# A change to a kernel

A Trainium2 kernel in raw Bass. Each change is traced through the code before it is run; then its result is given, and at the end why.

## The inputs

From the reference program:

~~~python
D_MODEL = 1024
BATCH = 1
SEQ = 512
DEPTH = 1
CTX_LEN = 256
GRID_W = 64
D_MIX = D_MODEL
HEAD_DIM = 64
ATT_HEADS = 8
ATT_KV_HEADS = 2
GQA_GROUP = ATT_HEADS // ATT_KV_HEADS
D_ATT = ATT_HEADS * HEAD_DIM
D_ATT_KV = ATT_KV_HEADS * HEAD_DIM
ATT_SCALE = HEAD_DIM ** -0.5
ROPE_THETA = 10000.0
ROPE_PAIRS = HEAD_DIM // 4
Q_BLOCK = 128
RWKV_HEADS = 8
RWKV_HEAD = 64
D_RWKV = RWKV_HEADS * RWKV_HEAD
D_DECAY_LORA = 64
D_AAA_LORA = 64
D_GATE_LORA = 128
D_RWKV_IN = 3 * D_RWKV + D_DECAY_LORA + D_AAA_LORA + D_GATE_LORA
D_IN = D_ATT + 2 * D_ATT_KV + D_RWKV_IN
ATT_CUTS = (D_ATT, D_ATT + D_ATT_KV, D_ATT + 2 * D_ATT_KV)
RWKV_CUTS = (D_RWKV, 2 * D_RWKV, 3 * D_RWKV, 3 * D_RWKV + D_DECAY_LORA,
             3 * D_RWKV + D_DECAY_LORA + D_AAA_LORA)
N_EXPERTS = 16
CAPACITY_FACTOR = 2
D_EXPERT = D_MODEL
N_MOD = 6
LN_EPS = 1e-5
RMS_EPS = 1e-6
GN_EPS = 64e-5
L2_EPS = 1e-12
ALPHA = (2.0 * DEPTH) ** 0.25
BETA = (8.0 * DEPTH) ** -0.25
DEPTH_2 = 2
N_HEADS_DIL = 6
def setup_inputs(seed=0):
    out = dict(first_inputs(seed))
    for name, value in second_inputs(seed + 1).items():
        if name != "x":
            out[name + "_2"] = value
    return out
def setup_inputs(seed=0):
    import zlib
    import numpy as np
    out = dict(_drawn_inputs(seed))
    spreads = {}
    factors = {'q_gain': 8.0,
     'k_gain': 8.0,
     'decay_up': 8.0,
     'lnx_g': 4.031,
     'lnx_b': 8.0,
     'diff_subln_gain_2': 4.851}
    for name, (base, spread) in spreads.items():
        noise = np.random.default_rng([zlib.crc32(name.encode()), seed]).standard_normal(out[name].shape)
        drawn = base * np.exp(spread * noise) if base else spread * noise
        out[name] = __import__('jax').numpy.asarray(drawn.astype(out[name].dtype))
    for name, factor in factors.items():
        out[name] = (out[name] * factor).astype(out[name].dtype)
    return out
~~~

## The kernel

This version passes the check below. Parts that the changes do not touch are left out, as marked.

~~~python
from contextlib import ExitStack
import math
import numpy as np
import concourse.bass as bass
from concourse import mybir
F32 = mybir.dt.float32
F32R = mybir.dt.float32r
ALU = mybir.AluOpType
ACT = mybir.ActivationFunctionType
AX = mybir.AxisListType
P = 128
D = 1024
KD = D // P
T, TC = 512, 256
NT, NTC = T // P, TC // P
NTA = NT + NTC
NALL = T + TC
# ... lines 18 to 26 left out
SLOT = 4096
RING = 4
NEG = -1.0e30
def constants():
    t = np.arange(P)
    ident = np.eye(P, dtype=np.float32)
# ... lines 33 to 62 left out
    mult = np.zeros(rel.shape)
# ... lines 64 to 69 left out
    bias = np.concatenate([dil, dif])
# ... lines 71 to 78 left out
    def past(self, *key):
        lane, n = self.known.get(key, ("pe", 0))
        assert not self.final or key in self.known, key
        return self.sems[lane], n
class Lane:
    def __init__(self, name, engine, sem, marks):
        self.name, self.engine, self.sem, self.marks = name, engine, sem, marks
        self.wait_ge = engine.wait_ge
        self.n = 0
    def did(self, ins, *key):
        self.n += 1
        if key:
            self.marks.now[key] = (self.name, self.n)
    def name_last(self, *key):
        self.marks.now[key] = (self.name, self.n)
    def own(self):
        return self.sem, self.n
def build(nc, a, out, known, final, upto, debug):
    ctx = ExitStack()
    marks = Marks(known, final)
    with ctx:
# ... lines 100 to 105 left out
        arena = ctx.enter_context(nc.sbuf_tensor("arena", [P, ARENA - RING_WORDS], F32))
# ... lines 107 to 115 left out
        banks = ctx.enter_context(nc.psum_tensor("banks", [P, 8, 512], F32))
        used = [0]
# ... lines 118 to 147 left out
        ring_full = [sem(f"ring_full{i}") for i in range(RING + 4)]
        small_in = [sem(f"small_in{i}") for i in range(40)]
        stored = sem("stored")
        past = marks.past
        V, S, TE, G = nc.vector, nc.scalar, nc.tensor, nc.gpsimd
        views = {"final_x": None}
        def program(l_):
            me = l_
            n_loads, smalls, stages = [0], {}, []
# ... lines 157 to 184 left out
            def hold_stream(after):
                if me.name == "sp":
                    for e in ("pe", "act", "dve", "pool"):
                        me.wait_ge(*past("end", after, e))
            def small(key, pairs, after=None, when=()):
                smalls[key] = (small_in[len(smalls)], 16 * len(pairs))
                if me.name == "sp":
                    for k in when:
                        me.wait_ge(*past(*k))
                    if after:
                        for e in ("pe", "act", "dve", "pool"):
                            me.wait_ge(*past("end", after, e))
                    for dst, src in pairs:
                        me.engine.dma_start(dst, src).then_inc(smalls[key][0], 16)
            def stage(name, fence=True, **fns):
                if me.name == "sp":
                    stages.append(name)
                    return
                fn = fns.get(me.name)
                if fn is not None:
                    if stages and fence:
                        for other in ("pe", "act", "dve", "pool"):
                            me.wait_ge(*past("end", stages[-1], other))
                    fn(me)
                me.name_last("end", name, me.name)
                stages.append(name)
            def split(l, name, v, unit, depth):
                x_, lo, hi, n = unit
                if l is act:
                    if n is not None:
                        l.wait_ge(ring_full[n[0] % RING], n[1])
                    if v >= depth:
                        l.wait_ge(*past(name, "used", v - depth))
                    l.did(S.activation(hi, x_, ACT.Copy).then_inc(l.sem, 1), name, "hi", v)
                else:
                    l.wait_ge(*past(name, "hi", v))
                    l.did(V.tensor_tensor(lo, x_, hi, ALU.subtract).then_inc(l.sem, 1), name, "lo", v)
# ... lines 222 to 226 left out
            def products(name, groups, act_extra=None, dve_extra=None, pool_fn=None, units=(), depth=2, fence=True, before=None, presplit=0, begun=None):
# ... lines 228 to 231 left out
                def f_pe(l):
                    for i, g in enumerate(groups):
                        if i >= 8:
                            l.wait_ge(*past(name, "read", i - 8))
# ... lines 236 to 238 left out
                        for n in g.get("loads", ()):
                            l.wait_ge(ring_full[n[0] % RING], n[1])
                        for k in g.get("have", ()):
                            l.wait_ge(*smalls[k])
# ... lines 243 to 255 left out
                        l.did(ins.then_inc(l.sem, 1), name, "made", i)
# ... lines 257 to 262 left out
                def reader(who):
                    def f(l):
# ... lines 265 to 267 left out
                        for i, g in enumerate(groups):
# ... lines 269 to 271 left out
                            if g.get("first", (None,))[0] == who:
                                l.wait_ge(*past(name, "made", i))
                                g["first"][1](l, banks[:, i % 8, :])
                            if g["by"] == who:
                                l.wait_ge(*past(name, "made", i))
# ... lines 277 to 292 left out
            def copy_out(dst, view=lambda b: b):
                def read(l, bank):
                    if l is act:
                        l.did(S.activation(dst, view(bank), ACT.Copy).then_inc(l.sem, 1))
                    else:
                        l.did(V.tensor_copy(dst, view(bank)).then_inc(l.sem, 1))
# ... lines 299 to 304 left out
            ident = keep.take(P)
            ones = keep.take(P)
            mixT_at = keep.at
# ... lines 308 to 311 left out
            modcol = keep.take(48, 2)
# ... lines 313 to 315 left out
            def norm_stage(name, src, dst, tiles, need, affine=None, into=None):
# ... lines 317 to 320 left out
                def f_dve(l):
                    for k in need:
                        l.wait_ge(*smalls[k])
# ... lines 324 to 334 left out
                    for i in range(tiles):
                        l.did(V.tensor_scalar(dst(i), src(i), mv[:, i, 0:1], rs[:, i:i + 1], ALU.subtract, ALU.mult).then_inc(l.sem, 1))
                    if affine:
                        g, b = affine
                        l.wait_ge(*l.own())
                        for i in range(tiles):
                            l.did(V.tensor_tensor(dst(i), dst(i), g, ALU.mult).then_inc(l.sem, 1), name, "gained", i)
# ... lines 342 to 344 left out
                def f_pool(l):
                    if affine:
                        for i in range(tiles):
                            l.wait_ge(*past(name, "gained", i))
                            l.did(G.tensor_tensor(dst(i), dst(i), affine[1], ALU.add).then_inc(l.sem, 1))
                stage(name, dve=f_dve, act=f_act, pool=f_pool)
            m = base.branch()
            hT = m.take(KD, NALL)
            cols = m.take(64)
            xc = m.take(NTA, D)
            xn = m.take(NTA, D)
# ... lines 356 to 362 left out
            rows = m.take(P)
# ... lines 364 to 382 left out
            def silu_c(l):
                l.did(V.reduce_sum(sel, ident.rearrange("p (a b) -> p b a", b=32), axis=AX.X).then_inc(l.sem, 1))
# ... lines 385 to 403 left out
            class Mods:
# ... lines 405 to 407 left out
                def pe(self, l):
                    for i in range(len(self.slots) + 1):
                        if i < len(self.slots):
                            self.rows(l, i)
                        if i >= 1:
                            self.spread(l, i - 1)
                def rows(self, l, i):
                    n, (ld, w) = self.slots[i]
                    l.wait_ge(ring_full[ld[0] % RING], ld[1])
                    if i >= 4:
                        l.wait_ge(*past(self.name, "part", i - 4))
# ... lines 419 to 422 left out
                    l.did(ins.then_inc(l.sem, 1), self.name, "rows", i)
                    l.name_last("freed", ld[0])
                def spread(self, l, i):
                    n, (ld, w) = self.slots[i]
                    l.wait_ge(*past(self.name, "part", i))
                    if i >= 4:
                        l.wait_ge(*past(self.name, "out", i - 4))
                    part = self.part[:, i % 4, :]
                    if n // 2 in (2, 5):
                        for j in range(4):
                            TE.matmul(banks[:, 4 + i % 4, j * P:(j + 1) * P],
                                      ident[0:48, 4 * n + j:4 * n + j + 1].to_broadcast([48, P]), self.brow[0:48, :],
                                      start=(j == 0), stop=False, skip_group_check=True)
                        ins = TE.matmul(banks[:, 4 + i % 4, :], self.wide, part, start=False, stop=True, skip_group_check=True)
                    else:
                        for j in range(4):
                            cut = pairs_of(part, j) if n // 2 in (3, 4) else part[:, j * P:(j + 1) * P]
                            ins = TE.matmul(banks[:, 4 + i % 4, 2 * j:2 * j + 2], cut, sel[:, 0:2], start=True, stop=True)
                    l.did(ins.then_inc(l.sem, 1), self.name, "spread", i)
                def act(self, l):
                    for i in range(len(self.slots) + 1):
                        if i and self.slots[i - 1][0] == 10:
                            l.wait_ge(*past("roped"))
                        if i < len(self.slots):
                            l.wait_ge(*past(self.name, "rows", i))
                            if i >= 4:
                                l.wait_ge(*past(self.name, "spread", i - 4))
                            l.did(S.activation(self.part[:, i % 4, :], banks[:, i % 4, :], ACT.Copy).then_inc(l.sem, 1),
                                  self.name, "part", i)
                        if i >= 1:
                            self.settle(l, i - 1)
                def settle(self, l, i):
# ... lines 455 to 457 left out
                    if n // 2 in (2, 5):
                        dst = (gt1 if n // 2 == 2 else gt2)[:, n % 2 * 512:n % 2 * 512 + 512]
                        l.did(S.activation(dst, bank, ACT.Copy).then_inc(l.sem, 1), self.name, "out", i)
                    else:
                        for j in range(4):
                            l.did(S.activation(modcol[:, 4 * n + j, :], bank[:, 2 * j:2 * j + 2], ACT.Identity,
                                               bias=bcol[:, 4 * n + j:4 * n + j + 1]).then_inc(l.sem, 1), self.name, "out", i)
            norm_stage("norm1", lambda i: xc[:, i, :], lambda i: xn[:, i, :], NTA, ["x"])
            mods = Mods("mods1", list(enumerate(first_mods)), *front_mod)
            def mods_pe(l):
                for e in ("dve", "pool"):
                    l.wait_ge(*past("end", "c_T", e))
                mods.pe(l)
            stage("mods1", fence=False, pe=mods_pe, act=mods.act)
            def transpose_groups(src, dst_of, n_tiles, tile0, nk, col=None, width=P):
                gs = []
                for k in range(nk):
                    def read(l, bank, k=k):
                        v = bank[:, 0:n_tiles * P]
                        if col is None:
                            if l is act:
                                l.did(S.activation(dst_of(k), v, ACT.Copy).then_inc(l.sem, 1))
                            else:
                                l.did(V.tensor_copy(dst_of(k), v).then_inc(l.sem, 1))
                        else:
                            sc, sh = col(k)
                            if l is act:
                                l.did(S.activation(dst_of(k), v, ACT.Identity, bias=sh, scale=sc).then_inc(l.sem, 1))
                            else:
                                l.did(V.tensor_scalar(dst_of(k), v, sc, sh, ALU.mult, ALU.add).then_inc(l.sem, 1))
                    gs.append({"by": halves(k), "read": read, "mms": [
                        ("t", (lambda b, i=i: b[:, i * P:(i + 1) * P]), src(tile0 + i)[:, k * P:(k + 1) * P], ident)
                        for i in range(n_tiles)]})
                return gs
            m = base.branch()
            w_in_hT = m.at
            hT = m.take(KD, NALL)
            m.take(64)
            sft = m.take(NRW, NALL)
            qkv = m.take(NT, 768)
            kvc = m.take(NTC, 256)
            after_proj = m.branch()
            pb = m.take(2, 772)
            tmp = m.take(2, NALL)
            m.take(2 * NRW)
            m.take(P)
            def pad_zero(l):
                for i in range(2):
                    for c in (0, 513, 514, 771):
                        l.did(G.memset(pb[:, i, c:c + 1], 0.0).then_inc(l.sem, 1))
            def cols_read(l, bank):
                l.did(V.tensor_copy(cols[:, 0:34], bank[:, 0:34]).then_inc(l.sem, 1))
                l.wait_ge(*l.own())
# ... lines 511 to 523 stand in the diff
            gain2 = gt2[:, 0:2 * HD]
            rope = shaped(gt2[:, 2 * HD:2 * HD + NT * 64], (NT, 64))
            small("qk", [(gain2[:, 0:HD], a["q_gain"].to_broadcast([P, HD])), (gain2[:, HD:2 * HD], a["k_gain"].to_broadcast([P, HD])),
                         (rope, a["k_rope"]), (brow2[0:48, :], brows)], after="norm1")
            ws.append(stream(w_in[:, :, 4 * 512:5 * 512], (KD, 512)))
            later_mods = [(n, stream_mod(n)) for n in range(4, 8)]
            in_mix_r, in_hT_r = parts_of("mix_r", mixT_at, KD * T), parts_of("in_hT_r", w_in_hT, KD * NALL)
            m.at += -m.at % 8
            in_r = parts_of("in_r", m.at, KD * TC + 4096)
            ctx_hi = in_r(m.at, KD, TC)
            m.take(KD, TC)
            hi_at = m.at
            m.take(2, 2048)
# ... lines 537 to 547 stand in the diff
                o, at_, u = c0 % 512, (n[0] % RING) * SLOT, len(units)
                hi = in_r(hi_at + (u % 2) * 2048, KD, width)
                lo = ring_r(at_, KD, 512)[:, :, o:o + width]
                units.append((region(at_, KD, 512)[:, :, o:o + width], lo, hi, n))
                return u, hi, lo, n
            for c0 in (0, 256, 512):
                u, hi, lo, n = unit(c0, 256)
                for t in range(NTA if c0 == 512 else NT):
                    dst = qkv[:, t, c0:c0 + 256] if t < NT else kvc[:, t - NT, :]
# ... lines 557 to 563 stand in the diff
                    def read(l, bank, j=j, t0=t0, t1=t1, o=o):
                        if j >= 2 and t0 == 0:
                            l.wait_ge(*past("shifted", j - 2))
                        l.did(S.activation(pb[:, j % 2, t0 + o:t1 + o], bank[:, 0:t1 - t0], ACT.Copy).then_inc(l.sem, 1),
                              "projected", j, t0)
                    groups.append({"loads": [n], "unit": u, "by": "act", "read": read,
                                   "mms": three(lambda b, n=t1 - t0: b[:, 0:n], [
                                       ((hi[:, k, :], lo[:, k, :]), h_parts(k, t0, t1)) for k in range(KD)])})
                groups[-1]["then"] = lambda l, j=j: shift(l, j)
            def shift(l, j):
                l.wait_ge(*past("projected", j, T))
                p, tt = pb[:, j % 2, :], tmp[:, j % 2, :]
                for t0, t1, o in ((0, T, 1), (T, NALL, 3)):
                    l.did(V.tensor_tensor(tt[:, t0:t1], p[:, t0 + o - 1:t1 + o - 1], p[:, t0 + o + 1:t1 + o + 1], ALU.add).then_inc(l.sem, 1))
                l.wait_ge(*l.own())
                l.did(V.tensor_scalar(tt, tt, hmu[:, j:j + 1], None, ALU.mult).then_inc(l.sem, 1))
                l.wait_ge(*l.own())
# ... lines 581 to 587 stand in the diff
                N = len(steps)
                units = [(pairs[p][e], t) for p, t in steps for e in range(2)]
                sbs, pt, st = bufs
                NB = len(sbs)
                sb = lambda u: sbs[u % NB]
                cs = lambda u: st[:, u % NB, :]
                nset = 2 if lam is not None else 1
                full = width(0) == width(NT - 1)
                n_key = [width(t) // P for t in range(NT)]
                groups = lambda k: range((2 * n_key[steps[k][1]] + 3) // 4)
                tiles = lambda k: [(v, j) for v in range(2) for j in range(n_key[steps[k][1]])]
                def sbank(u, s):
                    if nset == 1 and not full:
                        return u % 4
                    return (u % 2) * 2 + s
                tb_of, cnt = {}, 0
                for k in range(N):
                    for g in groups(k):
                        tb_of[k, g] = (4 + cnt % 3, cnt)
                        cnt += 1
                by_cnt = {c: kg for kg, (_, c) in tb_of.items()}
                def sc_view(u, s, w):
                    if w > 512:
                        return banks[:, sbank(u, 0):sbank(u, 0) + 2, :].rearrange("p a b -> p (a b)")[:, 0:w]
                    return banks[:, sbank(u, s), 0:w]
                def f_pe(l):
                    for k in need:
                        l.wait_ge(*smalls[k])
                    def scores(k, which=(0, 1)):
                        def free(u):
                            if u >= ahead:
                                l.wait_ge(*past(name, "max" if bias is not None else "E", u - ahead))
# ... lines 620 to 622 left out
                        both = [[(sc_view(u, s, width(units[u][1]))[:, c:c + n], q, kk)
                                 for s, pieces in enumerate(score(*units[u])) for q, kk, c, n in pieces]
# ... lines 625 to 635 left out
                                l.did(ins.then_inc(l.sem, 1), name, "S", 2 * k + v)
                    def turn(k):
                        for v in range(2):
                            l.wait_ge(*past(name, "P", 2 * k + v))
                        for g in groups(k):
                            b, c = tb_of[k, g]
                            if c >= 3:
                                l.wait_ge(*past(name, "T", *by_cnt[c - 3]))
                            for m, (v, j) in enumerate(tiles(k)[4 * g:4 * g + 4]):
                                ins = TE.transpose(banks[:, b, m * P:(m + 1) * P], sb(2 * k + v)[:, j * P:(j + 1) * P], ident)
                            l.did(ins.then_inc(l.sem, 1), name, "turned", k, g)
                    def values(k):
# ... lines 648 to 650 left out
                        for g in groups(k):
# ... lines 652 to 659 left out
                    ahead = 4 if nset == 1 and not full else 2
# ... lines 661 to 663 left out
                    for k in range(N + 2):
# ... lines 665 to 669 left out
                        elif ahead == 4:
                            if 1 <= k < N - 1:
                                scores(k + 1)
                        elif 1 <= k < N:
                            scores(k)
                        if bias is None and 1 <= k <= N:
                            turn(k - 1)
                        if k >= 2:
                            values(k - 2)
                        if bias is not None and 1 <= k <= N:
                            turn(k - 1)
                def f_dve(l):
# ... lines 682 to 689 left out
                    def finish(u):
                        c, w = cs(u), width(units[u][1])
# ... lines 692 to 696 left out
                                                         op0=ALU.mult, op1=ALU.add).then_inc(l.sem, 1), name, "P", u)
                        else:
                            l.did(V.tensor_scalar(p1, p1, c[:, 4:5], None, ALU.mult).then_inc(l.sem, 1), name, "P", u)
                    lag = 3 if nset == 2 else 2
                    if bias is None:
                        for k in range(N + 1):
# ... lines 703 to 707 left out
                            if k < N:
                                for u in (2 * k, 2 * k + 1):
                                    l.wait_ge(*past(name, "S", u))
                                    if u >= NB:
                                        l.wait_ge(*past(name, "turned", (u - NB) // 2, groups((u - NB) // 2)[-1]))
# ... lines 713 to 715 left out
                    for u in range(2 * N + lag):
                        if u < 2 * N:
# ... lines 718 to 720 left out
                            if u >= NB:
                                k = (u - NB) // 2
                                l.wait_ge(*past(name, "turned", k, groups(k)[-1]))
# ... lines 724 to 739 left out
                def f_act(l):
# ... lines 741 to 749 left out
                    def normal(u):
                        p1 = sb(u)[:, 0:width(units[u][1])]
                        l.wait_ge(*past(name, "R", u))
                        l.did(S.activation(p1, p1, ACT.Copy, scale=cs(u)[:, 4:5]).then_inc(l.sem, 1), name, "N", u)
                    def evac(k):
                        for g in groups(k):
                            l.wait_ge(*past(name, "turned", k, g))
# ... lines 757 to 760 left out
                                               banks[:, tb_of[k, g][0], 0:m * P], ACT.Copy).then_inc(l.sem, 1), name, "T", k, g)
                    def out_(k):
                        p, t = steps[k]
                        if t == NT - 1:
                            l.wait_ge(*past(name, "pv", k))
                            for to, rows in dst(pairs[p]):
                                l.did(S.activation(to, banks[rows, 7, :], ACT.Copy).then_inc(l.sem, 1), name, "out", p)
# ... lines 768 to 793 left out
            def part_two():
# ... lines 795 to 813 left out
                def qk_dve(l):
# ... lines 815 to 837 left out
                    l.wait_ge(*smalls["qk"])
# ... lines 839 to 847 left out
                    for t in range(NT):
                        v = qkv[:, t, 0:640].rearrange("p (h x y e) -> p h x y e", h=10, x=2, y=2)
                        t1, t2 = v[:, :, :, 0, :], v[:, :, :, 1, :]
# ... lines 851 to 853 left out
                        l.did(V.tensor_tensor(r1, t1, cs, ALU.mult).then_inc(l.sem, 1))
                        l.did(V.tensor_tensor(r2, t2, sn, ALU.mult).then_inc(l.sem, 1))
                        l.did(V.tensor_tensor(r3, t2, cs, ALU.mult).then_inc(l.sem, 1))
                        l.did(V.tensor_tensor(r4, t1, sn, ALU.mult).then_inc(l.sem, 1))
                        l.wait_ge(*l.own())
                        l.did(V.tensor_tensor(t1, r1, r2, ALU.subtract).then_inc(l.sem, 1))
# ... lines 860 to 866 left out
                def qk_pe(l):
                    l.wait_ge(*smalls["qk"])
# ... lines 869 to 876 left out
                for p in range(4):
                    def read(l, bank, p=p):
                        if l is act:
                            l.did(S.activation(qT[:, p, :], bank, ACT.Copy, scale=HD ** -0.5).then_inc(l.sem, 1))
                        else:
                            l.did(V.tensor_scalar(qT[:, p, :], bank, HD ** -0.5, None, ALU.mult).then_inc(l.sem, 1))
# ... lines 883 to 903 left out
            def part_three():
# ... lines 905 to 1013 left out
                def th_act(l, n, d):
                    nm = f"rk{n}"
                    l.wait_ge(*past(nm, "in", d))
                    for j in range(4):
                        c = 4 * d + j
                        l.did(S.activation(BK(n, d, 0)[:, j, :], banks[:, 3, j * P:(j + 1) * P], ACT.Tanh, bias=halfa[:, c:c + 1],
                                           scale=0.5).then_inc(l.sem, 1), nm, "th", d)
# ... lines 1021 to 1094 left out
                        l.did(ins.then_inc(l.sem, 1), ro, "turned", t)
# ... lines 1096 to 1229 left out
                def step(n):
                    nm, nx, co, sq_, before = f"rk{n}", f"rk{n + 1}", f"core{n}", f"seq{n}", f"seq{n - 1}"
                    more = n < NTA - 1
                    has_y = lambda m, d: order[d][m] < NT
                    def step_pe(l):
# ... lines 1235 to 1324 left out
                        def turn(d):
                            if d:
                                l.wait_ge(*past(co, "BKt", 0))
                            for c in range(2):
                                for q2 in range(2):
                                    for e in range(2):
                                        ins = TE.transpose(banks[:, 4 + c, (2 * q2 + e) * P:(2 * q2 + e + 1) * P],
                                                           BK(n, d, e)[:, 2 * c + q2, :], ident)
                            l.did(ins.then_inc(l.sem, 1), co, "turned", d)
# ... lines 1334 to 1424 left out
                    def step_act(l):
# ... lines 1426 to 1434 left out
                        def whole(d):
# ... lines 1436 to 1520 left out
                    def step_dve(l):
# ... lines 1522 to 1533 left out
                        def turned(i, d):
# ... lines 1535 to 1685 left out
            def part_four():
# ... lines 1687 to 1700 left out
                small("ln1", [(xr, a["x"][0].rearrange("(t p) n -> p t n", p=P)),
                              (g1, a["ln1_g"].to_broadcast([P, D])), (b1, a["ln1_b"].to_broadcast([P, D])),
                              (rw.rearrange("p (b j) e -> p b (j e)", j=2), a["router_w"][0].rearrange("(b p j) e -> p b (j e)", p=P, j=2)), (slots, a["k_slots"])],
                      after="rwkv5")
# ... lines 1705 to 1722 left out
                def out_pe(l):
# ... lines 1724 to 1736 left out
                            l.did(ins.then_inc(l.sem, 1), wt, "made", t, hf)
# ... lines 1738 to 1742 left out
                    def turn(t):
                        l.wait_ge(*past(wt, "xh", t))
                        for hf in range(2):
                            for i in range(4):
                                k = 4 * hf + i
                                ins = TE.transpose(banks[:, 2 * t + hf, i * P:(i + 1) * P], pairs_of(xh[:, t, :], k), ident)
                            l.did(ins.then_inc(l.sem, 1), wt, "turned", t, hf)
# ... lines 1750 to 1947 left out
                def ex_pe(l):
                    def gather(i):
                        k, part = i % 8, i // 8
                        cols, bank = ((slice(0, 256), banks[:, k, 0:256]), (slice(256, 512), banks[:, 4 + k % 4, 0:256]),
# ... lines 1952 to 2018 left out
                            l.did(ins.then_inc(l.sem, 1), ex, "turned", q, hf)
# ... lines 2020 to 2069 left out
                def xin_read(l, i):
                    k, part = i % 8, i // 8
# ... lines 2072 to 2194 left out
            def part_five():
                x = region(base.at, NT, D)
                hT_at = base.at + 4 * D
                hT = region(hT_at, KD, T)
# ... lines 2199 to 2256 left out
                        l.did(ins.then_inc(l.sem, 1), name, "turned", t, hf)
                def between(name, coef, key, last=False, done=None, ahead=None):
# ... lines 2259 to 2274 left out
                                                   ACT.Copy).then_inc(l.sem, 1), name, "hi", t, hf)
# ... lines 2276 to 2281 left out
                                l.did(S.activation(hi, w_, ACT.Copy).then_inc(l.sem, 1), nxt, "hi", 0)
# ... lines 2283 to 2303 left out
                    def f_dve(l):
# ... lines 2305 to 2312 left out
                        def scale(t):
# ... lines 2314 to 2318 left out
                        def evac(t):
                            for hf in range(2):
                                l.wait_ge(*past(name, "hi", t, hf))
                                ks, ts = slice(4 * hf, 4 * hf + 4), slice(t * P, (t + 1) * P)
                                l.did(V.tensor_tensor(hT_lo[:, ks, ts], four(banks[:, 2 * t + hf, :]), hT_hi[:, ks, ts],
                                                      ALU.subtract).then_inc(l.sem, 1), name, "lo", t)
# ... lines 2325 to 2356 left out
                        l.did(G.tensor_tensor(lo, w_, hi, ALU.subtract).then_inc(l.sem, 1), nxt, "lo", 0)
                    stage(name, fence=done is None, act=f_act, dve=f_dve, pe=f_pe, pool=f_pool if ahead else None)
                def opening(ahead):
# ... lines 2360 to 2392 left out
                                                   ACT.Copy).then_inc(l.sem, 1), name, "hi", t, hf)
# ... lines 2394 to 2404 left out
                        l.did(S.activation(w_hi, w_, ACT.Copy).then_inc(l.sem, 1), nxt, "hi", 0)
# ... lines 2406 to 2414 left out
                    def f_dve(l):
# ... lines 2416 to 2437 left out
                        def scale(t):
# ... lines 2439 to 2443 left out
                        def evac(t):
                            for hf in range(2):
                                l.wait_ge(*past(name, "hi", t, hf))
                                ks, ts = slice(4 * hf, 4 * hf + 4), slice(t * P, (t + 1) * P)
                                l.did(V.tensor_tensor(hT_lo[:, ks, ts], four(banks[:, 2 * t + hf, :]), hT_hi[:, ks, ts],
                                                      ALU.subtract).then_inc(l.sem, 1), name, "lo", t)
# ... lines 2450 to 2470 left out
                        l.did(V.tensor_tensor(w_lo, w_, w_hi, ALU.subtract).then_inc(l.sem, 1), nxt, "lo", 0)
# ... lines 2472 to 2479 left out
                def ffn(l_, f_, early, behind, hooks=None):
# ... lines 2481 to 2501 left out
                    gs, units = [], []
                    n, w = stream_many([((KD, 256), src(wg, 0)), ((KD, 256), src(wu, 0))])
                    for f in range(2):
# ... lines 2505 to 2508 left out
                        def read(l, bank, f=f):
                            l.did(S.activation(hid[:, f, :], bank, ACT.Silu).then_inc(l.sem, 1), nm, "silu", f)
# ... lines 2511 to 2540 left out
                    def operand(v, name):
                        e, at_ = v % 2, raw_at[v % 4]
# ... lines 2543 to 2546 left out
                        if name == "S12":
                            at_ = sums_at[e]
                            return region(at_, KD, P), parts(at_, KD, P), parts(at_ + 1024, KD, P)
                        at_ = gt_at + 1024 * e
# ... lines 2551 to 2583 left out
                        l.did(S.activation(dparts[d][0], diff[d], ACT.Copy).then_inc(l.sem, 1), sx, "hi", d)
# ... lines 2585 to 2588 left out
                        l.did(V.tensor_tensor(dparts[d][1], diff[d], dparts[d][0], ALU.subtract).then_inc(l.sem, 1), sx, "lo", d)
# ... lines 2590 to 2613 left out
                    def hi_act(l, v, name):
# ... lines 2615 to 2621 left out
                        x_, lo, hi = operand(v, name)
                        l.did(S.activation(hi, x_, ACT.Copy).then_inc(l.sem, 1), sx, "hi", v, name)
                    def lo_dve(l, v, name):
# ... lines 2625 to 2629 left out
                        x_, lo, hi = operand(v, name)
                        l.did(V.tensor_tensor(lo, x_, hi, ALU.subtract).then_inc(l.sem, 1), sx, "lo", v, name)
# ... lines 2632 to 2637 left out
                    whole = (region(raw_at[0], KD, 256), ring_r(raw_at[0], KD, 256), parts(t_at[2], KD, 256))
# ... lines 2639 to 2687 left out
                    for u in range(pairs):
                        n, _ = downs[u // 2]
                        at_ = (n[0] % RING) * SLOT + (u % 2) * 2 * D
# ... lines 2691 to 2698 left out
                    def s_pe(l):
# ... lines 2700 to 2709 left out
                        for v in range(1, NU):
                            for p in (1, 5, 7, 6, 2, 3, 4) if v > 1 else (1, 7, 6, 5, 2, 3, 4):
# ... lines 2712 to 2725 left out
                                _, a_lo, a_hi = operand(v, name)
# ... lines 2727 to 2732 left out
                                l.did(ins.then_inc(l.sem, 1), sx, "P", p, v)
# ... lines 2734 to 2770 left out
                    def s_dve(l):
# ... lines 2772 to 2779 left out
                        def product(v):
                            if v % 2:
                                l.wait_ge(*past(sx, "silu768", v - 1))
                                l.wait_ge(*past(sx, "C21", v))
                                l.did(V.tensor_tensor(tail768(v), c3, tail768(v), ALU.mult).then_inc(l.sem, 1), sx, "hid", v)
                            if ("dve", v) in hooks:
                                hooks["dve", v](l)
# ... lines 2787 to 2829 left out
                    def down_pe(l):
                        def tile(u, t):
                            _, w_lo, w_hi, n = w_units[u]
                            for c in range(2):
                                f, ts = 2 * u + c, slice(t * P, (t + 1) * P)
                                for hf in range(2):
                                    ns = slice(hf * 512, (hf + 1) * 512)
                                    h_hi, h_lo = h_his[u][:, c, ts], hid_lo[:, f, ts]
# ... lines 2838 to 2842 left out
                        def used(u):
# ... lines 2844 to 2869 left out
                def mixer(l_, early, behind):
# ... lines 2871 to 2886 left out
                    units, unit_of = [], {}
                    for u, (c0, width) in enumerate(unit_cols):
                        n = ws[c0 // 512][0]
                        o, at_ = c0 % 512, (n[0] % RING) * SLOT
# ... lines 2891 to 2899 left out
                    for c0 in sorted(list(fm) + list(tm)):
                        n, w = ws[c0 // 512]
                        u, lo, hi = unit_of[c0]
                        if c0 in fm:
                            i = fm[c0]
                            hi, lo = (ap[:, :, 0:P] for ap in (hi, lo))
                            def read(l, bank, i=i):
                                if 10 <= i < 13:
                                    if l is act:
                                        l.did(S.activation(qk[:, i, :], bank, ACT.Copy, scale=HD ** -0.5).then_inc(l.sem, 1))
                                    else:
                                        l.did(V.tensor_scalar(qk[:, i, :], bank, HD ** -0.5, None, ALU.mult).then_inc(l.sem, 1))
                                else:
                                    copy_out(qk[:, i, :])(l, bank)
# ... lines 2914 to 2938 left out
                    attention(nm + "dil", ((0, 1), (2, 3), (4, 5)), width, s_dil, lambda h, j: vt[:, j, h * HD:(h + 1) * HD],
                              lambda pair: [(mixT[:, pair[0] // 2, :], slice(0, P))], HD ** -0.5,
                              ([region(extra + i * T, T) for i in range(6)], pt, stats[:, 64:112].rearrange("p (a b) -> p a b", b=8)),
                              bias=lambda h, t: b_dil[h][:, 384 - P * t:T], need=(nm + "bias",))
# ... lines 2943 to 2948 left out
                    attention(nm + "dif", ((0, 1), (2, 3)), width, s_dif, lambda h, j: vt[:, j, 384 + h * HD:384 + (h + 1) * HD],
# ... lines 2950 to 2952 left out
                              bias=lambda h, t: b_dif[:, h, 384 - P * t:T], lam=lam[:, 4 + l_:5 + l_], need=(nm + "bias2",))
# ... lines 2954 to 3111 left out
                            l.did(ins.then_inc(l.sem, 1), on, "used", u)
# ... lines 3113 to 3207 left out
~~~

## The check

Each version is built for the chip and then run in the instruction-level simulator with its race detector on. The run must end, and the outputs must be finite and agree with the reference within bounds. A version can fail by a data race, a semaphore race, a deadlock, NaN or inf, wrong values, a read of memory that it has not written, or a refusal by the build. The simulator fills memory that was never written with NaN and refuses most reads of bytes that still belong to an earlier tile.

## Change 1, to the kernel above

~~~diff
--- before.py
+++ after.py
@@ -511,13 +511,6 @@
                 l.did(V.tensor_scalar(omu, cols[:, 0:NRW], -1.0, 1.0, ALU.mult, ALU.add).then_inc(l.sem, 1))
                 l.did(V.tensor_scalar(hmu, cols[:, 0:NRW], 0.5, None, ALU.mult).then_inc(l.sem, 1))
                 l.wait_ge(*l.own())
-            products("h_T",
-                     transpose_groups(lambda i: xn[:, i, :], lambda k: hT[:, k, 0:T], NT, 0, KD,
-                                      lambda k: (modcol[:, 8 + k, 0:1], modcol[:, k, 0:1])) +
-                     transpose_groups(lambda i: xn[:, i, :], lambda k: hT[:, k, T:NALL], NTC, NT, KD,
-                                      lambda k: (modcol[:, 8 + k, 1:2], modcol[:, k, 1:2])) +
-                     [{"have": ("cols",), "by": "dve", "read": cols_read,
-                       "mms": [("t", lambda b: b[:, 0:34], rows[0:34, :], ident[0:34, 0:34])]}], pool_fn=pad_zero)
             w_in = a["w_in"][0].rearrange("(k p) n -> p k n", p=P)
             ws = [stream(w_in[:, :, s * 512:(s + 1) * 512], (KD, 512)) for s in range(4)]
             brow2 = stats[:, 0:128]
@@ -537,11 +530,6 @@
             h_lo = in_hT_r(w_in_hT, KD, NALL)
             h_hi_of = lambda k, t0, t1: (in_mix_r(mixT_at, KD, T)[:, k, t0:t1] if t1 <= T else ctx_hi[:, k, t0 - T:t1 - T])
             h_parts = lambda k, t0, t1: (h_hi_of(k, t0, t1), h_lo[:, k, t0:t1])
-            def split_h(l):
-                for i in range(4):
-                    ks = slice(2 * i, 2 * i + 2)
-                    for j, (t0, t1, hi) in enumerate(((0, T, in_mix_r(mixT_at, KD, T)), (T, NALL, ctx_hi))):
-                        split(l, "w_in_h", 2 * i + j, (hT[:, ks, t0:t1], h_lo[:, ks, t0:t1], hi[:, ks, :], None), 2 * KD)
             groups, units = [], []
             def unit(c0, width):
                 n = ws[c0 // 512][0]
@@ -557,7 +545,10 @@
                     groups.append({"loads": [n], "unit": u, "by": "act", "read": copy_out(dst, lambda b: b[:, 0:256]),
                                    "mms": three(lambda b: b[:, 0:256], [
                                        (h_parts(k, t * P, (t + 1) * P), (hi[:, k, :], lo[:, k, :])) for k in range(KD)])})
-            groups[0]["after"] = [("w_in_h", "lo", 7)]
+            groups, whole = groups[8:], groups[:8]
+            groups[4]["after"] = [("h", "ctx_lo", 3)]
+            for i in range(4):
+                groups[i]["after"] = [("h", "read", 1, i)]
             for j in range(NRW):
                 u, hi, lo, n = unit(768 + j * P, P)
                 for t0, t1, o in ((0, T, 1), (T, NALL, 3)):
@@ -581,7 +572,123 @@
                 for t0, t1, o in ((0, T, 1), (T, NALL, 3)):
                     l.did(V.scalar_tensor_tensor(out=sft[:, j, t0:t1], in0=p[:, t0 + o:t1 + o], scalar=omu[:, j:j + 1],
                                                  in1=tt[:, t0:t1], op0=ALU.mult, op1=ALU.add).then_inc(l.sem, 1), "shifted", j)
-            products("w_in", groups, units=units, before=split_h)
+            BY_ACT = (1, 2, 4, 5, 7)
+            lat, ctxs = slice(0, T), slice(T, NALL)
+            def w_lo(l, u):
+                x_, lo, hi, _ = units[u]
+                l.wait_ge(*past("w_in", "hi", u))
+                l.did(V.tensor_tensor(lo, x_, hi, ALU.subtract).then_inc(l.sem, 1), "w_in", "lo", u)
+            def h_pe(l):
+                l.wait_ge(*smalls["cols"])
+                l.wait_ge(*past("end", "norm1", "dve"))
+                l.did(TE.transpose(banks[:, 0, 0:34], rows[0:34, :], ident[0:34, 0:34]).then_inc(l.sem, 1), "h", "cols")
+                def turn(k):
+                    if k < 4:
+                        l.wait_ge(*past("mods1", "out", k))
+                    else:
+                        l.wait_ge(*past("h", "hi", k - 4))
+                        l.wait_ge(*past("h", "full", k - 4))
+                    for t in range(NT):
+                        ins = TE.transpose(banks[:, 4 + k % 4, t * P:(t + 1) * P], xn[:, t, k * P:(k + 1) * P], ident)
+                    l.did(ins.then_inc(l.sem, 1), "h", "turned", k)
+                def turn_ctx(c):
+                    l.wait_ge(*past("h", "hi", 4 + c))
+                    l.wait_ge(*past("h", "full", 4 + c))
+                    for j in range(2):
+                        for t in range(NTC):
+                            ins = TE.transpose(banks[:, 4 + c, (2 * j + t) * P:(2 * j + t + 1) * P],
+                                               xn[:, NT + t, (2 * c + j) * P:(2 * c + j + 1) * P], ident)
+                    l.did(ins.then_inc(l.sem, 1), "h", "ctx_turned", c)
+                def product(u, t, k):
+                    _, lo, hi, _ = units[u]
+                    x_hi, x_lo = h_parts(k, t * P, (t + 1) * P)
+                    bank = banks[:, t, 0:256]
+                    TE.matmul(bank, x_hi, hi[:, k, :], start=(k == 0), stop=False)
+                    TE.matmul(bank, x_hi, lo[:, k, :], start=False, stop=False)
+                    return TE.matmul(bank, x_lo, hi[:, k, :], start=False, stop=(k == KD - 1))
+                for k in range(4):
+                    turn(k)
+                l.wait_ge(*past("w_in", "lo", 0))
+                l.wait_ge(*past("h", "cols_read"))
+                for t in range(NT):
+                    l.wait_ge(*past("mods1", "part", t))
+                for k in range(KD):
+                    l.wait_ge(*past("h", "lo", k))
+                    for t in range(NT):
+                        ins = product(0, t, k)
+                        if k == KD - 1:
+                            l.did(ins.then_inc(l.sem, 1), "h", "made", 0, t)
+                    if k < 4:
+                        turn(4 + k)
+                    elif k < 6:
+                        turn_ctx(k - 4)
+                    elif k == 6:
+                        turn_ctx(2)
+                        turn_ctx(3)
+                l.name_last("w_in", "used", 0)
+                l.wait_ge(*past("w_in", "lo", 1))
+                for t in range(NT):
+                    l.wait_ge(*past("h", "read", 0, t))
+                    for k in range(KD):
+                        ins = product(1, t, k)
+                    l.did(ins.then_inc(l.sem, 1), "h", "made", 1, t)
+                l.name_last("w_in", "used", 1)
+                l.name_last("freed", units[1][3][0])
+            def h_act(l):
+                def of(dst, k, v, at_):
+                    return S.activation(dst, v, ACT.Identity, bias=modcol[:, k, at_:at_ + 1], scale=modcol[:, 8 + k, at_:at_ + 1])
+                def read(u, t):
+                    l.wait_ge(*past("h", "made", u, t))
+                    whole[4 * u + t]["read"](l, banks[:, t, :])
+                    l.name_last("h", "read", u, t)
+                l.wait_ge(*l.own())
+                for k in range(KD):
+                    bank = banks[:, 4 + k % 4, :]
+                    l.wait_ge(*past("h", "turned", k))
+                    l.did(of(h_hi_of(k, 0, T), k, bank, 0).then_inc(l.sem, 1), "h", "hi", k)
+                    if k in BY_ACT:
+                        l.did(of(hT[:, k, lat], k, bank, 0).then_inc(l.sem, 1), "h", "full", k)
+                l.did(S.activation(units[1][2], units[1][0], ACT.Copy).then_inc(l.sem, 1), "w_in", "hi", 1)
+                l.wait_ge(*past("h", "ctx_turned", 3))
+                for t in range(NT):
+                    read(0, t)
+                for c in range(4):
+                    for j in range(2):
+                        k = 2 * c + j
+                        l.did(of(h_hi_of(k, T, NALL), k, banks[:, 4 + c, 256 * j:256 * j + 256], 1).then_inc(l.sem, 1), "h", "ctx_hi", c)
+                for t in range(NT):
+                    read(1, t)
+            def h_dve(l):
+                def of(dst, k, v, at_):
+                    return V.tensor_scalar(dst, v, modcol[:, 8 + k, at_:at_ + 1], modcol[:, k, at_:at_ + 1], ALU.mult, ALU.add)
+                l.wait_ge(*past("h", "cols"))
+                cols_read(l, banks[:, 0, :])
+                l.name_last("h", "cols_read")
+                x_, lo, hi, n = units[0]
+                l.wait_ge(ring_full[n[0] % RING], n[1])
+                l.did(V.tensor_copy(hi, x_).then_inc(l.sem, 1), "w_in", "hi", 0)
+                w_lo(l, 0)
+                for k in range(KD):
+                    l.wait_ge(*past("h", "hi", k))
+                    if k not in BY_ACT:
+                        l.did(of(hT[:, k, lat], k, banks[:, 4 + k % 4, :], 0).then_inc(l.sem, 1), "h", "full", k)
+                    l.wait_ge(*past("h", "full", k))
+                    l.did(V.tensor_tensor(h_lo[:, k, lat], hT[:, k, lat], h_hi_of(k, 0, T), ALU.subtract).then_inc(l.sem, 1), "h", "lo", k)
+                w_lo(l, 1)
+                for c in range(4):
+                    l.wait_ge(*past("h", "ctx_hi", c))
+                    for j in range(2):
+                        k = 2 * c + j
+                        l.did(of(hT[:, k, ctxs], k, banks[:, 4 + c, 256 * j:256 * j + 256], 1).then_inc(l.sem, 1))
+                    l.wait_ge(*l.own())
+                    ks = slice(2 * c, 2 * c + 2)
+                    l.did(V.tensor_tensor(h_lo[:, ks, ctxs], hT[:, ks, ctxs], ctx_hi[:, ks, :], ALU.subtract).then_inc(l.sem, 1), "h", "ctx_lo", c)
+            def h_pool(l):
+                for e in ("pe", "act"):
+                    l.wait_ge(*past("end", "mods1", e))
+                pad_zero(l)
+            stage("h_T", fence=False, pe=h_pe, act=h_act, dve=h_dve, pool=h_pool)
+            products("w_in", groups, units=units, fence=False, presplit=2)
             pass
             def attention(name, pairs, width, score, val, dst, scale, bufs, bias=None, lam=None, need=(), mid=None, pool_fn=None):
                 steps = [(p, t) for p in range(len(pairs)) for t in range(NT)]
~~~

### Trace

1. The diff, hunk by hunk.
 - Hunk 1 removes `products("h_T", ...)`: 8 latent and 8 context transpose groups, the `cols` group, `pool_fn=pad_zero`, and the stage's fence.
 - Hunk 2 removes `split_h`, which wrote `h_lo` and both `hi` copies.
 - Hunk 3 cuts `groups` to `groups[8:]`, keeps the first 8 in `whole`, and puts new `"after"` keys on groups 0 to 4.
 - Hunk 4 adds `h_pe`, `h_act`, `h_dve`, `h_pool` on banks 0-7, `hT`, `h_lo`, `ctx_hi`, the mixT region, the unit `hi` buffers and `pb`. Both `stage("h_T", fence=False, ...)` and `products("w_in", ..., fence=False, presplit=2)` go unfenced.

2. PSUM entry. Does the `cols` transpose into bank 0 overwrite a mods1 result not yet read? `later_mods` starts at 4, so mods1 has slots 0..3, with rows in banks 0-3 and spreads in banks 4-7. On PE, `spread(l, 3)` already waited `past(self.name, "part", 3)`, and ACT's count for part 3 covers parts 0..2. Bank 0 is free. `turn(0..3)` into banks 4..7 wait `("mods1", "out", k)`, ACT's last read of each bank.

3. Source data. `xn` is written by norm1's DVE (no affine, so no Pool add), and PE waits `past("end", "norm1", "dve")`. `rows` is covered by `smalls["cols"]`. `modcol` is written by ACT: ACT itself waits `l.own()`, and DVE reads it only after `("h", "hi", k)`, which follows that wait. These close.

4. Latent loop. k=0: PE turns into bank 4; ACT writes hi 0; 0 is not in `BY_ACT`, so DVE waits hi 0, writes `hT`, waits `("h","full",0)`, and subtracts into `h_lo`. `h_lo` sits at `w_in_hT`, the address of `hT`, so this is an in-place elementwise subtract. k=1: ACT does hi and full; DVE waits full 1. k=4: `turn(4)` runs after the k=0 products and waits hi 0 and full 0, so bank 4 has no reader left. k=7: `turn(7)` was issued after the k=3 products; full 7 is ACT's. ACT and DVE never read one bank together, since DVE starts after hi k and ACT's next read is another bank.

5. Product banks. `product(0, t, k)` accumulates into banks 0-3, one bank per t, so each bank holds a single open group. The Trainium skill's page on PSUM says `first_mm` clears bits over the whole bank, which harms nothing here. `cols_read` is waited for before bank 0 is reused. Unit 1 waits `("h", "read", 0, t)` before restarting bank t.

6. Context banks. `turn_ctx(c)` uses bank 4+c after hi 4+c and full 4+c. c=3 waits hi 7 and full 7, whose transpose was issued at k=3, while `turn_ctx(3)` runs at k=6. ACT writes ctx_hi c, then DVE reads the same bank after `("h","ctx_hi",c)`. The `l.own()` wait precedes the subtract over both k values. No overlap.

7. Cycles? ACT's `read(0, t)` waits ctx_turned 3 and made 0, both independent of ACT's later work. PE's unit 1 waits `("w_in","lo",1)`: DVE after its eight lo's, on ACT's hi 1, which precedes ACT's reads. DVE's ctx part waits ctx_hi, after `read(0,3)`. `groups[4]` waits ctx_lo 3. Every edge points forward, so there is no deadlock.

8. Does `qkv` overwrite live `xn`? Counting from `xc`: `xc` is 0..6143, `xn` 6144..12287. `sft` is 14*768 = 10752 words, and `qkv` follows at 10752..13823, over `xn` tiles 4 and 5. ACT's first `qkv` write stands after `l.wait_ge(*past("h", "ctx_turned", 3))`, the last read of `xn`. `sft` writes come later still, through `projected`. Closed.

9. Weight units 0 and 1. DVE waits `ring_full` for unit 0 and makes hi and lo. Unit 1 is in the same slot (both `c0 // 512 == 0`); ACT has no own `ring_full` wait, but it has waited turned 7, which PE issued after waiting `("w_in","lo",0)`, which follows DVE's `ring_full`. The chain is ordered. `used` 0 and 1 and `freed` are named after the relevant matmuls. How `presplit` is used is in omitted lines. Whether `hi_at` overlaps an old mods1 buffer is decided in omitted takes too.

10. Remaining groups. After the cut, groups 0..3 are c0=512, t=0..3, in banks 0..3, each after `("h","read",1,i)`. Group 4 is the first context tile and waits ctx_lo 3, which clears banks 4..7 for groups 4..7 and makes the context operand complete. Group 8 onward uses the ordinary `read` i-8 wait. This is sound for PE.

11. Waits that went with the removed fence. The old `products("w_in", ...)` was fenced, so in `stage` PE, ACT and DVE each waited `past("end", stages[-1], other)` for all of pe, act, dve and pool of `h_T`. Which of these is replaced? PE, ACT and DVE are replaced by named marks in steps 5 to 10. For Pool, `h_pool` waits mods1's pe and act, then runs `pad_zero`: `G.memset(pb[:, i, c:c + 1], 0.0)` for c in (0, 513, 514, 771), i in 0..1, eight writes.

12. Who reads those columns? `shift` on DVE, for j=0, t0=0, o=1: `p[:, t0 + o - 1:t1 + o - 1]` is columns 0..511, and `p[:, t0 + o + 1:t1 + o + 1]` is 2..513. For (512, 768, 3): 514..769 and 516..771. All four pads are read. ACT's `pb` writes are 1..512 and 515..770, so ACT writes no pad.

13. Is there a path from the memsets to that read? `shift` waits only `past("projected", j, T)`, an ACT mark. ACT's chain goes to PE's made marks and onward to `h_pe`, `h_dve` and ring loads. In the printed `h_pe`, `h_act` and `h_dve`, no wait names a Pool mark of `h_T`. The new `"after"` keys are ACT and DVE marks. The DMA side: `small("qk", ..., after="norm1")` waits an earlier Pool count, and the printed streams around it show no hold on `h_T`. So DVE's read of columns 0, 513, 514 and 771 is unordered with Pool's memsets, for j=0 and j=1 alike. The engines run separate streams ordered only by semaphores, as the Trainium skill's overview states. A wait inside the omitted parts of `products` is not shown, and it would have to name Pool.

14. Ranking. Numerics look sound: lo is full minus hi whichever engine made full. In time the eight memsets probably land long before the first shift, so values would likely be right; the defect is the missing order, present on every schedule, which the race detector should report. The forecast is a data race on the `pb` pad columns between Pool's `pad_zero` and DVE's `shift`; the remaining doubt is the omitted body of `products`.

Verdict before the run: it fails with a data race (chance of passing: 27 in 100).

### Result

The version failed with a data race.

~~~text
RaceCondition: Single-core race (core 0)
READ(arena) without proper synchronization with prior op WRITE(arena) which is Pool instruction #7, but this READ is only synchronized with Pool instructions through #6.
Prior Instruction I-33951 :  PL Memset wait:S[act_results]>=22 out=[dt.float32@arena_set+27304:[[36824, 128], [1, 1]]] mode=Const constant=0  update:S[pool_results]++1
Current Instruction I-27808 : DVE TensorTensor wait:S[act_results]>=63 out=[dt.float32@arena_set+28848:[[36824, 128], [1, 512]]] in=[dt.float32@arena_set+27304:[[36824, 128], [1, 512]], dt.float32@arena_set+27306:[[36824, 128], [1, 512]]] op=AluOpType.add  update:S[dve_results]++1
~~~

## Trying a fix

Step 13 found it. Pool #7 is `pad_zero`'s first memset, at 27304, column 0 of `pb[:, 0, :]`; the DVE add reads 27304 and 27306 and writes `tmp` at 28848, after act_results 63 alone. `shift`, the pads' sole printed reader, must wait for Pool's `h_T` end.

~~~diff
--- before.py
+++ after.py
@@ -563,4 +563,6 @@
                 groups[-1]["then"] = lambda l, j=j: shift(l, j)
             def shift(l, j):
+                if j == 0:
+                    l.wait_ge(*past("end", "h_T", "pool"))
                 l.wait_ge(*past("projected", j, T))
                 p, tt = pb[:, j % 2, :], tmp[:, j % 2, :]
~~~

The `h_T` end mark of Pool counts all eight memsets, so DVE's first add follows both buffers' pads; `j == 1` and later stand behind it in DVE's queue. Pool waits only for `mods1`, so no cycle arises, and no buffer or count changes. The run had already reached the first shift. The remaining risk is a second missing order in the unfenced `w_in` stage or in the left-out use of `presplit`. Chance of passing: 84 in 100.

The patched version passed the check.

The patched version passed, which confirms in the simulator, not on a chip, that Pool's end mark was the missing order; the check found no second fault behind it. It cures the fault. Waiting at `j == 0` for all eight memsets also holds the first shift for the second buffer's pads, needed only at `j == 1`. By the printed code the same wait at the tail of `h_dve` would also order the reads.

## Why change 1 failed

The Trainium skill's overview gives the deciding rule: the engines run in parallel and are ordered only by semaphores, and unsynchronised access to the same memory is a real hazard. Before the change, the fenced `w_in` stage waited for every engine's end mark of `h_T`, Pool's included, and `pad_zero` was the `pool_fn` of `h_T`. A chip could read stale pads too.

The trace in hindsight. The forecast was right. Steps 11 to 13 decided it, and they hold: the removed fence carried the Pool wait, and no wait in the printed code replaced it. Step 13 left open a Pool wait inside the omitted part of `products`; the message settles that DVE had none that covered this read. Step 2's slot count rests on the unprinted `first_mods`, inferred from `later_mods` starting at 4. Step 9 left `presplit` and `hi_at` open; the pass of the patched version shows no fault there, in the simulator only.

To carry over. When a fenced stage is made unfenced, list what each engine read and wrote in the stages that the fence covered. For each such access that conflicts with a later one, on another engine or, outside TensorE, on the same one (a read after a write or a write after either; in PSUM, also two engines' reads of one bank and quadrant), find the wait, the drain or the chain of waits that orders the two. Include small side jobs such as zeroing pad columns on Pool.
